# A change to a kernel

A Trainium2 kernel in raw Bass. Each change is traced through the code before it is run; then its result is given, and at the end why.

## The inputs

From the reference program:

~~~python
D_MODEL = 1024
BATCH = 1
SEQ = 512
DEPTH = 1
SSM_HEADS = 16
SSM_HEAD_DIM = 64
SSM_WIDTH = SSM_HEADS * SSM_HEAD_DIM
SSM_GROUPS = 2
SSM_STATE = 128
CONV_WIDTH = 4
CHUNK = 128
CONV_DIM = SSM_WIDTH + 2 * SSM_GROUPS * SSM_STATE
ATT_HEADS = 16
ATT_HEAD_DIM = 64
ATT_WIDTH = ATT_HEADS * ATT_HEAD_DIM
Q_BLOCK = 128
MIX_WIDTH = SSM_WIDTH + ATT_WIDTH
D_FF = 4 * D_MODEL
SPLITS = [SSM_WIDTH,
          SSM_WIDTH + CONV_DIM,
          SSM_WIDTH + CONV_DIM + SSM_HEADS,
          SSM_WIDTH + CONV_DIM + SSM_HEADS + ATT_WIDTH,
          SSM_WIDTH + CONV_DIM + SSM_HEADS + 2 * ATT_WIDTH,
          SSM_WIDTH + CONV_DIM + SSM_HEADS + 3 * ATT_WIDTH]
IN_COLS = SPLITS[-1] + ATT_HEADS
DEEPNORM_ALPHA = (2.0 * DEPTH) ** 0.25
DEEPNORM_BETA = (8.0 * DEPTH) ** -0.25
LN_EPS = 1e-5
RMS_EPS = 1e-5
CHUNK_2 = 64
N_PREV_CHUNKS = 8
BAND = N_PREV_CHUNKS + 1
D_MIX = D_MODEL
HEAD_DIM = 64
ATTN_WIDTH = D_MIX // 2
N_ATTN_HEADS = ATTN_WIDTH // HEAD_DIM
CONV_K = 3
def setup_inputs(seed=0):
    out = dict(first_inputs(seed))
    for name, value in second_inputs(seed + 1).items():
        if name != "x":
            out[name + "_2"] = value
    return out
def setup_inputs(seed=0):
    import zlib
    import numpy as np
    out = dict(_drawn_inputs(seed))
    spreads = {}
    factors = {'b_ada': 2.808,
     'conv_b': 8.0,
     'ssm_norm_w': 2.728,
     'ln1_b': 4.015,
     'ln2_b': 4.179,
     'q_norm_g_2': 8.0,
     'k_norm_g_2': 8.0,
     'rel_bias_2': 8.0}
    for name, (base, spread) in spreads.items():
        noise = np.random.default_rng([zlib.crc32(name.encode()), seed]).standard_normal(out[name].shape)
        drawn = base * np.exp(spread * noise) if base else spread * noise
        out[name] = __import__('jax').numpy.asarray(drawn.astype(out[name].dtype))
    for name, factor in factors.items():
        out[name] = (out[name] * factor).astype(out[name].dtype)
    return out
~~~

## The kernel

This version passes the check below. Parts that the changes do not touch are left out, as marked.

~~~python
from contextlib import ExitStack
import numpy as np
import concourse.bass as bass
from concourse import mybir
F32 = mybir.dt.float32
F32R = mybir.dt.float32r
ALU = mybir.AluOpType
ACT = mybir.ActivationFunctionType
AX = mybir.AxisListType.X
P = 128
S = 512
D = 1024
TB = S // P
KT = D // P
# ... lines 15 to 25 left out
FF = 4096
QUARTERS = FF // D
# ... lines 28 to 34 left out
U_XBC = 1
# ... lines 36 to 41 left out
U_WO2 = U_WO1 + 4
U_FF1 = U_WO2 + 4
QK_UNITS = tuple(range(U_QK, U_QK + 2)) + tuple(range(U_QK1, U_QK1 + 6))
U_QKV2 = U_FF1 + 8 * QUARTERS
U_CP = U_QKV2 + 6
U_WO3 = U_CP + 4
U_FF2 = U_WO3 + 4
UNITS = U_FF2 + 8 * QUARTERS
# ... lines 50 to 54 left out
N_FF1 = (6, 2)
N_QKV2 = (N_FF1[0] + 2 * QUARTERS, N_FF1[1] + 2 * QUARTERS)
N_WO3 = (N_QKV2[0] + 2, N_QKV2[1] + 1)
N_FF2 = (N_WO3[0] + 1, N_WO3[1] + 1)
P_WO2 = 1
P_FF1 = P_WO2 + 2
# ... lines 61 to 73 stand in the diff
XS_ORDER = (8, 9, 0, 2, 4, 6, 1, 3, 5, 7)
SSM_BANKS = (0, 1, 2, 3, 4, 5, 0, 1)
ADA_COL = 256
PT_BANKS = ((7, 2, 3), (1, 2, 3))
# ... lines 78 to 90 left out
        self.eng, self.sem, self.n, self.extra = eng, sem, 0, 0
# ... lines 92 to 95 left out
    def enter(self, i, per, first=0):
        self.start, self.per, self.extra = self.n, per, i * per - first * per
# ... lines 98 to 100 left out
def build(nc, x, c, w_ada, b_ada, w_in, conv_w, conv_b, dt_bias, a_log, d_skip, ssm_norm_w, f_bias,
# ... lines 102 to 104 left out
    with ExitStack() as ctx:
        def sb(name, shape, dt=F32):
            return ctx.enter_context(nc.sbuf_tensor(name, shape, dt))
        def sem(name):
            return ctx.enter_context(nc.semaphore(name))
        bank = [ctx.enter_context(nc.psum_tensor(f"bank{b}", [P, 512], F32)) for b in range(8)]
        raw = sb("raw", [P, 2, 2048])
        w_hi = sb("w_hi", [P, 2, 2048], F32R)
        w_lo = sb("w_lo", [P, 2, 2048], F32R)
# ... lines 114 to 116 left out
        a_hi, a_lo = [None] * 2, [None] * 2
        for n in (1, 0):
            a_hi[n], a_lo[n] = sb(f"a_hi{n}", [P, KT, S], F32R), sb(f"a_lo{n}", [P, KT, S], F32R)
        tmp = sb("tmp", [P, 2, S])
# ... lines 121 to 155 left out
        x1 = view(14336, TB, D)
        row = view(18432, 4, D)
        rl = view(0, 2, S)
        qkv2 = view(4096, 3, TB, 512)
# ... lines 160 to 168 left out
        ident = sb("ident", [P, P])
# ... lines 170 to 180 left out
        mod = sb("mod", [P, 80])
# ... lines 182 to 185 left out
        st = sb("st", [P, 16])
# ... lines 187 to 189 left out
        mv = sb("mv", [P, TB, 2])
        nhalf = sb("nhalf", [P, 64])
# ... lines 192 to 197 left out
        V_BADA, V_CONVW, V_CONVB, V_SSM = 0, 48, 96, 108
# ... lines 199 to 201 left out
        landed = [sem("landed0"), sem("landed1")]
        dt_hi_made, dt_made, x0_lo = sem("dt_hi_made"), sem("dt_made"), sem("x0_lo")
        w_hi_made, w_lo_made, ticks = sem("w_hi_made"), sem("w_lo_made"), sem("ticks")
        evac = [sem("evac0"), sem("evac1")]
        even_done = sem("even_done")
        turned = sem("turned")
        tile_made, a_hi_made, a_lo_made = sem("tile_made"), sem("a_hi_made"), sem("a_lo_made")
# ... lines 209 to 230 left out
        inv_made, inv_out, inv_in = sem("inv_made"), sem("inv_out"), sem("inv_in")
        band_hi, band_lo = sem("band_hi"), sem("band_lo")
        square_made, square_added, square_mm = sem("square_made"), sem("square_added"), sem("square_mm")
        s_mm, mx_made, p_made = sem("s_mm"), sem("mx_made"), sem("p_made")
# ... lines 235 to 241 stand in the diff
        rel_raw, ext_made = sem("rel_raw"), sem("ext_made")
        ext_out, rel_in, rel_made, pool_in = sem("ext_out"), sem("rel_in"), sem("rel_made"), sem("pool_in")
        rel_flip, bias_made = sem("rel_flip"), sem("bias_made")
        m_made, m_mm, out_sent = sem("m_made"), sem("m_mm"), sem("out_sent")
# ... lines 246 to 254 left out
        block = ctx.enter_context(nc.Block())
# ... lines 256 to 264 left out
        def pairs_loaded(u0):
            return sum(u <= u0 and u % 2 == u0 % 2 for u in QK_UNITS)
# ... lines 267 to 272 left out
        def own(half):
            return slice(HD * half, HD * half + HD)
        def other(half):
            return slice(HD - HD * half, P - HD * half)
        def by_query(features, side):
            return features.rearrange("p (q n) -> p q n", q=TB)[:, (slice(0, 4, 3), slice(1, 3))[side]]
# ... lines 279 to 284 stand in the diff
            return att[:, h // 2] if h < 16 else att2[:, h // 2 % 2]
        band_q, band_k = a_hi[1][:, 0:4].bitcast(F32), a_lo[1][:, 0:4].bitcast(F32)
        dt_hi = a_hi[1][:, 0].rearrange("p (k n) -> p k n", k=KT)
        dt_lo = a_lo[1][:, 0].rearrange("p (k n) -> p k n", k=KT)
        @block.sync
        def _(sp):
            def load(i, per, u0, src, k, split=True):
                if split and not (isinstance(i, int) and i * per + u0 < 3):
                    sp.wait_ge(w_lo_made, at(i, per, u0 - 1))
                sp.dma_start(raw[:, u0 % 2].rearrange("p (k n) -> p k n", k=k), src).then_inc(landed[u0 % 2], 16)
            def columns(i, per, u0, w, col, split=True):
                load(i, per, u0, w[:, :, bass.ds(col, 256)], 8, split)
# ... lines 297 to 337 left out
            def feed_forward(u0, w1, w2):
                with sp.Fori(0, QUARTERS) as i:
                    for b in range(4):
                        columns(i, 8, u0 + b, w1, at(i, D, 256 * b))
                    for b in range(4):
                        rows(i, 8, u0 + 4 + b, w2, at(i, 8, 4 * (b % 2)), 512 * (b // 2))
# ... lines 344 to 392 left out
        def _(pool):
            link = Link(pool, pool_link)
            def constants():
# ... lines 396 to 412 left out
                pool.memset(nhalf[:], -0.5).then_inc(consts, 1)
# ... lines 414 to 417 left out
            def inv_root(n, src, dst, scale, eps, signal, o=0):
                link(pool.tensor_scalar(st2[:, o:o + n], src, scale, eps, ALU.mult, ALU.add))
                pool.tensor_tensor(dst, st2[:, o:o + n], nhalf[:, 0:n], ALU.pow).then_inc(signal, 1)
            def head_root(n):
                pool.wait_ge(qk_sq, n + 1)
                part = head_rs[:, 32 * n:32 * n + 32]
                inv_root(32, part, part, 1.0 / HD, EPS2, qk_rs, 32 * n)
# ... lines 425 to 437 stand in the diff
            def save_rows():
                pool.wait_ge(scanned, 5)
                pool.dma_start(acs_d, dtf[0:16, 1, :]).then_inc(acs_out, 16)
                hi_part, rest = dtf[32:48, 3, :], dtf[32:48, 4, :]
                pool.wait_ge(w_lo_made, U_XBC + 5)
                pool.tensor_copy(hi_part.bitcast(F32R), dtf[32:48, 1, :]).then_inc(cum_hi, 1)
                pool.wait_ge(cum_hi, 1)
                pool.tensor_tensor(rest.bitcast(F32R), dtf[32:48, 1, :], hi_part, ALU.subtract).then_inc(cum_hi, 1)
                pool.wait_ge(cum_hi, 2)
                pool.dma_start(ncum_d[0], hi_part.bitcast(F32R)).then_inc(cum_out, 16)
                pool.dma_start(ncum_d[1], rest.bitcast(F32R)).then_inc(cum_out, 16)
# ... lines 449 to 490 left out
            def relative_mask():
                pool.wait_ge(rel_in, 32)
                pool.memset(relt[0:64, 0, :, 0:64], NEG).then_inc(rel_made, 1)
# ... lines 494 to 496 left out
            for part in range(4):
                if part % 2 == 0:
                    pool.wait_ge(w_hi_made, 1 + part // 2)
                cols = slice(512 * part, 512 * part + 512)
                ins = pool.tensor_tensor(w_lo[:, U_XBC % 2, cols], raw[:, U_XBC % 2, cols], w_hi[:, U_XBC % 2, cols].bitcast(F32), ALU.subtract)
# ... lines 502 to 516 left out
            def add_squares(pair):
                pool.wait_ge(square_made, pair + 1)
                if pair == 1:
                    ins = pool.tensor_tensor(square_sum, tmp[:, 0], tmp[:, 1], ALU.add)
                else:
                    pool.wait_ge(square_added, pair - 1)
                    ins = pool.tensor_tensor(square_sum, square_sum, tmp[:, pair % 2], ALU.add)
                ins.then_inc(square_added, 1)
# ... lines 525 to 537 left out
            lo(U_WO2)
            lo(U_WO2 + 1)
            rms_root(1, RMS_EPS)
            lo(U_WO2 + 2)
            load_row(1, ln1_g)
# ... lines 543 to 552 stand in the diff
                    for b in range(8):
                        lo(u0 + b + 2, i, 8)
# ... lines 555 to 573 stand in the diff
                pool.wait_ge(cp_read, 5 + n)
                link(pool.tensor_tensor(z, z, y, ALU.mult))
                link(pool.tensor_scalar(y, z, v1[:, V_CW2 + 4 + n:V_CW2 + 5 + n], None, ALU.mult))
                for lag in (1, 2):
                    w = v1[:, V_CW2 + 4 - 2 * lag + n:V_CW2 + 5 - 2 * lag + n]
                    link(pool.tensor_scalar(part[:, lag:], z[:, 0:S - lag], w, None, ALU.mult))
                    link(pool.tensor_tensor(y[:, lag:], y[:, lag:], part[:, lag:], ALU.add))
            def gate_conv(n):
                pool.wait_ge(cp_read, 7 + n)
                pool.wait_ge(a_lo_made, T_MIX + 2 + n)
                pool.tensor_tensor(tmp[:, 0], cp[:, 4 + n], cp[:, n], ALU.mult).then_inc(tile_made, 1)
            for u in range(U_CP, U_WO3):
# ... lines 586 to 595 left out
            pool.tensor_tensor(st[:, 12:16], st[:, 4:8], st[:, 4:8], ALU.mult).then_inc(r2_made, 1)
            feed_forward(U_FF2, 6)
        @block.scalar
        def _(act):
            link = Link(act, act_link)
            def hi(u0, i=0, per=0, late=0):
                act.wait_ge(landed[u0 % 2], at(i, 8 * per, 16 * (u0 // 2 + u0 % 2 + pairs_loaded(u0))))
                if not (isinstance(i, int) and i * per + u0 < 3):
                    act.wait_ge(ticks, at(i, 2 * per, 2 * u0 - 2 + late))
                act.activation(w_hi[:, u0 % 2], raw[:, u0 % 2], ACT.Copy).then_inc(w_hi_made, 1)
            def turned_hi(r0, buf, k, b, scale, bias=None):
                act.wait_ge(turned, r0 + k + 1)
                if bias is None:
                    act.activation(a_hi[buf][:, k], bank[b][:], ACT.Copy, scale=scale).then_inc(a_hi_made, 1)
# ... lines 610 to 616 stand in the diff
                    act.wait_ge(a_hi_made, t0 + k + 1)
                    if t0 + k >= 2:
                        act.wait_ge(a_lo_made, t0 + k - 1)
                    act.activation(tmp[:, k % 2], a_hi[buf][:, k].bitcast(F32), ACT.Identity, scale=-1.0, bias=bias(k)).then_inc(tile_made, 1)
                for k in range(KT):
                    turned_hi(r0, buf, k, k, scale(k), bias(k))
# ... lines 623 to 630 stand in the diff
                for t in range(TB):
                    act.wait_ge(after, n(t))
                    act.activation(junk, src[:, t], ACT.Square, accum_out=st[:, t:t + 1]).then_inc(y_sq, 1)
                    act.wait_ge(y_sq, 4 * turn + t + 1)
            def probabilities(h, src, dst):
                act.wait_ge(mx_made, h + 1)
                for q in range(TB):
                    n = (q + 1) * P
                    act.activation(dst[:, QO[q]:QO[q] + n], src(q), ACT.Exp, bias=mxs[:, h % 2, q:q + 1],
# ... lines 640 to 645 left out
            def fetch_inverse(h):
# ... lines 647 to 649 left out
                dst = inv_row if h < 16 else inv_row2
# ... lines 651 to 668 left out
            def feed_forward(u0, m0, n0, i, units):
                for b in range(2):
                    for j in range(4):
                        if j == 2:
                            hi(u0 + 2 * b + 2, i, 8)
                        elif b and j == 0:
                            hi(u0 + 3, i, 8)
                        k = 4 * b + j
                        act.wait_ge(ticks, at(i, 16, 2 * (u0 + 2 * b) + j + 1))
                        act.wait_ge(tile_made, at(i, 8, m0 + k - 1))
                        act.activation(rl[:, k % 2], bank[4 * b + j][:], ACT.Relu).then_inc(evac[b], 1)
                        act.wait_ge(evac[b], at(i, 8, 4 * n0[b] + j + 1))
                        act.activation(a_hi[1][:, k], rl[:, k % 2], ACT.Square).then_inc(a_hi_made, 1)
                for b in range(5, units):
                    hi(u0 + b, i, 8)
# ... lines 684 to 717 left out
            def copy_xs(m):
                b = XS_ORDER[m]
                act.wait_ge(xs_t, m + 1)
                dst = xs[:, b // 2, 512 * (b % 2):512 * (b % 2) + 512] if b < 8 else \
# ... lines 722 to 744 left out
            for n in range(CT):
                q = XBC_ORDER[n]
                act.wait_ge(ticks, 2 * U_XBC + n + 1)
                act.activation(xbc[:, q], bank[XBC_BANK[n % 4]][:], ACT.Identity, scale=v0[:, V_CONVW + 3 * CT + q:V_CONVW + 3 * CT + q + 1],
                               bias=v0[:, V_CONVB + q:V_CONVB + q + 1]).then_inc(tap_made, 1)
# ... lines 750 to 778 left out
            def split_hi(n, b):
# ... lines 780 to 783 left out
                for half in range(2):
                    first, second = (k_pair if n % 2 else q_pair)(pair, half)
# ... lines 786 to 811 left out
            def wo1_tile(n):
# ... lines 813 to 817 left out
                act.activation(yacc[:, t, 512 * half:512 * half + 512], bank[n % 2][:], ACT.Copy,
                               scale=st[:, 4 + t:5 + t]).then_inc(yacc_read, 1)
# ... lines 820 to 870 left out
            act.activation(st[:, 0:4], bank[2][:, 0:4], ACT.Copy).then_inc(y_sq, 4)
            act.wait_ge(ticks, 2 * U_WO1 + 7)
            hi(U_WO2)
            act.wait_ge(ticks, 2 * U_WO1 + 8)
            for n in (6, 7):
                wo1_tile(n)
            hi(U_WO2 + 1)
# ... lines 878 to 903 stand in the diff
            act.wait_ge(rel_flip, 1)
            for n in range(2):
                for half in range(2):
                    act.activation(relt[:, 1 - n, 4 * half:4 * half + 4].rearrange("p s k -> p (s k)"), bank[REL_BANKS[n][half]][:], ACT.Copy)\
                        .then_inc(bias_made, 1)
            hi(U_CP + 2)
            for n, band in enumerate((band_q, band_k)):
# ... lines 911 to 913 left out
            def mix_hi(j):
                act.wait_ge(tile_made, M_MIX + j + 1)
                act.activation(a_hi[1][:, MIX_K[j]], tmp[:, 0], ACT.Copy).then_inc(a_hi_made, 1)
            def band_high(pair):
                act.wait_ge(o_made, 16 + 2 * pair + 2)
                act.activation(a_hi[1][:, pair], att2[:, pair % 2], ACT.Copy).then_inc(band_hi, 1)
# ... lines 920 to 950 left out
            feed_forward(U_FF2, M_HID2, N_FF2, QUARTERS - 1, 8)
        @block.vector
        def _(dve):
            link = Link(dve, dve_link)
            def tile_lo(t0, m0, buf, k, i=0, per=0):
                dve.wait_ge(a_hi_made, at(i, per, t0 + 1))
                dve.tensor_tensor(a_lo[buf][:, k], tmp[:, m0 % 2], a_hi[buf][:, k].bitcast(F32), ALU.subtract)\
                    .then_inc(a_lo_made, 1)
            def tmp_free(t0, i=0, per=0):
                if not (isinstance(i, int) and i * per + t0 < 2):
                    dve.wait_ge(a_lo_made, at(i, per, t0 - 1))
            def split_affine(m0, buf, scale):
# ... lines 963 to 968 stand in the diff
                    dve.scalar_tensor_tensor(a_lo[buf][:, k0 + k], bank[banks[k]][:], scale(k), a_hi[buf][:, k0 + k].bitcast(F32),
                                             ALU.mult, ALU.subtract).then_inc(a_lo_made, 1)
            def maxima(h, src):
                if h:
                    dve.wait_ge(mx_made, h)
                for q in range(TB):
                    ins = dve.reduce_max(rinv[:, 0, q:q + 1], src(q), AX)
                link(ins)
# ... lines 977 to 990 left out
            def att_low(pair):
                dve.wait_ge(a_hi_made, T_ATT + pair + 1)
                dve.scalar_tensor_tensor(a_lo[0][:, pair], att[:, pair], v1[:, V_ATT + pair:V_ATT + pair + 1],
                                         a_hi[0][:, pair].bitcast(F32), ALU.mult, ALU.subtract).then_inc(a_lo_made, 1)
            def band_low(pair):
                dve.wait_ge(band_hi, pair + 1)
                dve.tensor_tensor(a_lo[1][:, pair], att2[:, pair % 2], a_hi[1][:, pair].bitcast(F32), ALU.subtract).then_inc(band_lo, 1)
            def half_stats(t, half):
                ins = dve.bn_stats(stat[:, 2 * t + half], x1[:, t, 512 * half:512 * half + 512])
                if half:
                    link(ins)
                    link(dve.bn_aggr(mv[:, t], stat[:, 2 * t:2 * t + 2].rearrange("p a b -> p (a b)")))
                    dve.tensor_scalar(mv[:, t, 1:2], mv[:, t, 1:2], LN_EPS, None, ALU.add).then_inc(ln_var, 1)
# ... lines 1004 to 1017 stand in the diff
                    dve.tensor_tensor(x1[:, t], x1[:, t], row[:, 2], ALU.add).then_inc(ln_made, 1)
            def wait_row(u0, p0, t, i=0, u_per=0, p_per=0):
                if t % 2 == 0:
                    dve.wait_ge(even_done, at(i, 2 * p_per, 2 * p0 + t // 2 + 1))
                else:
                    dve.wait_ge(ticks, at(i, 2 * u_per, 2 * u0 + 3 + t // 2))
            def feed_forward(u0, t0, m0, n0, p0, i, add):
                for b in range(2):
                    for j in range(4):
                        k = 4 * b + j
                        dve.wait_ge(evac[b], at(i, 8, 4 * n0[b] + j + 1))
                        tmp_free(t0 + k, i, 8)
                        dve.tensor_tensor(tmp[:, k % 2], rl[:, k % 2], rl[:, k % 2], ALU.mult).then_inc(tile_made, 1)
                        dve.wait_ge(tile_made, at(i, 8, m0 + k + 1))
                        tile_lo(t0 + k, m0 + k, 1, k, i, 8)
                for b in range(2):
                    for t in range(TB):
                        wait_row(u0 + 4 + 2 * b, p0 + b, t, i, 8, 2)
                        dve.wait_ge(evac[b], at(i, 8, 4 * (n0[b] + 1) + t))
                        add(b, t, slice(512 * b, 512 * b + 512))
            def weigh(acc, src, before, signal, middle=None, between=None):
# ... lines 1039 to 1041 left out
                for k in range(1, KT):
# ... lines 1043 to 1046 left out
                    ins = dve.scalar_tensor_tensor(acc, src(k), cact[:, k:k + 1], acc, ALU.mult, ALU.add)
# ... lines 1048 to 1054 left out
            def start():
# ... lines 1056 to 1067 left out
                for half in range(2):
                    cols = slice(1024 * half, 1024 * half + 1024)
# ... lines 1070 to 1079 left out
            def softplus(part):
# ... lines 1081 to 1099 left out
                else:
# ... lines 1101 to 1106 left out
                    for ch in range(TB):
                        cols = slice(ch * P, ch * P + P)
# ... lines 1109 to 1112 left out
            def convolve(n):
                q = XBC_ORDER[n]
                dve.wait_ge(tap_made, n + 1)
                for lag in (1, 2, 3):
                    w = V_CONVW + (3 - lag) * CT + q
                    ins = dve.scalar_tensor_tensor(xbc[:, q, lag:], bank[XBC_BANK[n % 4]][:, 0:S - lag], v0[:, w:w + 1],
# ... lines 1119 to 1137 left out
            def ssd():
# ... lines 1139 to 1160 left out
                for ch in range(TB):
# ... lines 1162 to 1169 left out
                    if ch:
                        for g in range(2):
                            part = slice(512 * g, 512 * g + 512)
                            d = e[:, 0, 8 * g:8 * g + 8].unsqueeze(2).broadcast_to([P, 8, HD])
                            ins = dve.tensor_tensor(by_head(off[:, part]), by_head(bank[2 + g][:]), d, ALU.mult)
                        link(ins)
                        link(dve.tensor_tensor(yc, off, yc, ALU.add))
                    for g in range(2):
                        part = slice(512 * g, 512 * g + 512)
                        dve.tensor_tensor(yc[:, part], bank[g][:], yc[:, part], ALU.add).then_inc(y_made, 1)
                    if ch < TB - 1:
                        if ch:
                            link(dve.tensor_tensor(by_head(prev), by_head(prev), per_head(e[:, 1]), ALU.mult))
                        for g in range(2):
                            part = slice(512 * g, 512 * g + 512)
# ... lines 1185 to 1224 left out
            def window_sums(n):
                src, at_ = cp[:, 6 + n], 0
                for lag in (1, 2) if n == 0 else (1, 2, 4, 8):
                    dst = cp[:, at_]
# ... lines 1229 to 1231 left out
            def pooling(n):
                u = cp[:, 6 + n]
                for po, place, w in ((0, 0, 2 if n == 0 else 8), (64, 1, 4 if n == 0 else 16)):
# ... lines 1235 to 1237 left out
                    ins = dve.scalar_tensor_tensor(u[h, 16:], cp[h, place, 16:], 1.0 / w, u[h, 16:], ALU.mult, ALU.subtract)
# ... lines 1239 to 1304 left out
            for t in range(TB):
                ins = dve.tensor_tensor(yacc[:, t], yacc[:, t], row[:, 0], ALU.mult)
            link(ins)
            dve.wait_ge(xre_in, 16)
            for t in range(TB):
                link(dve.scalar_tensor_tensor(yacc[:, t], xre[:, t], ALPHA, yacc[:, t], ALU.mult, ALU.add))
            dve.wait_ge(rs_made, 2)
            dve.wait_ge(g_made, 2)
            for half in range(2):
                for t in range(TB):
                    part = slice(512 * half, 512 * half + 512)
# ... lines 1316 to 1345 stand in the diff
            dve.wait_ge(ln_made, 4)
            for b in range(2):
                dve.wait_ge(evac[b], 4 * (N_FF1[b] + 2 * (QUARTERS - 1)))
            for t in range(TB):
# ... lines 1350 to 1357 stand in the diff
            def read_cp(n):
                dve.wait_ge(rrow_made, 1)
                dve.wait_ge(ticks, 2 * U_CP + n + 1)
                dve.tensor_tensor(cp[:, CP_ORDER[n]], bank[CP_BANKS[n % 2]][:], tmp[:, 1], ALU.mult).then_inc(cp_read, 1)
# ... lines 1362 to 1415 left out
            for half in range(2):
                for t in range(TB):
                    part = x1[:, t, 512 * half:512 * half + 512]
# ... lines 1419 to 1428 left out
        def _(pe):
            def three(out_, hi_a, lo_a, hi_b, lo_b, start, stop):
                pe.matmul(out_, hi_a, hi_b, start=start, stop=False)
                pe.matmul(out_, hi_a, lo_b, start=False, stop=False)
                return pe.matmul(out_, lo_a, hi_b, start=False, stop=stop)
# ... lines 1434 to 1463 left out
            def row_half(u0, b, s, act_buf, kk0, first, final, wait=None, i=0, per=0, ready=None):
# ... lines 1465 to 1467 left out
                for m, (k, t) in enumerate(order):
                    kk = kk0 + k
                    if wait and t == 0:
                        pe.wait_ge(a_lo_made, wait(kk))
                    if ready is not None and t == 0:
                        pe.wait_ge(ready, kk + 1)
                    a = slice(P * t, P * t + P)
                    w = slice(512 * k, 512 * k + 512)
                    last = three(bank[4 * s + t][:], a_hi[act_buf][:, kk, a], a_lo[act_buf][:, kk, a],
                                 w_hi[:, slot, w], w_lo[:, slot, w], first and k == 0, final and k == 3)
                    if m % 8 == 7:
                        last.then_inc(ticks, 1)
                    elif b == 1 and m % 8 == 3:
                        last.then_inc(even_done, 1)
            def row_pair(u0, s, n_use, act_buf, t0=None, i=0, per=0, uses=0, tstep=0):
                if n_use:
                    pe.wait_ge(evac[s], at(i, 4 * uses, 4 * n_use))
# ... lines 1485 to 1509 stand in the diff
                for n in (2 * d, 2 * d + 1):
                    if b == 0:
                        if d:
# ... lines 1513 to 1515 left out
                    for k in range(4):
                        a, w, kk = slice(P * (n % 4), P * (n % 4) + P), slice(512 * k, 512 * k + 512), 4 * b + k
                        last = three(bank[n % 2][:], a_hi[1][:, kk, a], a_lo[1][:, kk, a],
                                     w_hi[:, u % 2, w], w_lo[:, u % 2, w], kk == 0, kk == KT - 1)
                last.then_inc(ticks, 1)
# ... lines 1521 to 1527 left out
            def turn(src, n=KT, first=0, banks=range(KT)):
# ... lines 1529 to 1613 left out
            def products():
                pe.wait_ge(conv_act, 4)
                for b in range(2):
                    for k in range(4):
                        t, g = 2 * b + k // 2, k % 2
                        part = slice(P * t, P * t + P)
# ... lines 1620 to 1767 left out
            wo1_half(3, 1)
            pe.wait_ge(g_made, 4)
            pe.wait_ge(o_made, 16)
            pe.wait_ge(y_sq, 8)
# ... lines 1772 to 1788 stand in the diff
            for t in range(TB):
                last = pe.matmul(bank[4][:, P * t:P * t + P], st[:, 4 + t:5 + t].broadcast_to([P, P]), ident[:], start=True, stop=True)
            last.then_inc(rrow_mm, 1)
            pe.wait_ge(evac[0], 4 * N_WO3[0])
            def cp_tile(n):
                column_tile(U_CP + n // 2, n % 2, 0, bank[CP_BANKS[n % 2]][:])
            def cp_part(n, k0, k1):
                if k0 == 0:
                    if n % 2 == 0:
                        pe.wait_ge(w_lo_made, U_CP + n // 2 + 1)
                    if n in (4, 5):
                        pe.wait_ge(tile_made, M_MIX + n - 3)
# ... lines 1801 to 1804 left out
                if k1 == KT:
                    last.then_inc(ticks, 1)
# ... lines 1807 to 1879 left out
            pe.wait_ge(evac[1], 4 * N_FF2[1])
            turn(x1, 4, 0, N3_BANKS)
            row_half(U_WO3 + 2, 1, 0, 1, 0, False, True)
            pe.wait_ge(a_lo_made, T_N3 + 4)
            for t in range(TB):
                pe.wait_ge(evac[0], 4 * N_WO3[0] + t + 1)
                for k in range(4, KT):
# ... lines 1887 to 1893 stand in the diff
        "w_mlp1_2", "w_mlp2_2"]
def kernel(**inputs):
    import numpy as _np
    import concourse.bacc as _bacc
# ... lines 1898 to 1909 left out
~~~

## The check

Each version is built for the chip and then run in the instruction-level simulator with its race detector on. The run must end, and the outputs must be finite and agree with the reference within bounds. A version can fail by a data race, a semaphore race, a deadlock, NaN or inf, wrong values, a read of memory that it has not written, or a refusal by the build. The simulator fills memory that was never written with NaN and refuses most reads of bytes that still belong to an earlier tile. The race detector takes semaphore waits and drains, with what follows from them, as order. Queue order serves between TensorE's matmuls and transposes, except in the row-tile case below; on another engine it does not order a compute instruction's write after an earlier compute instruction's read, whatever the distance. It also counts as data races, when nothing orders them, two engines on one PSUM bank and 32-partition quadrant, reads included; two matmuls from different row tiles of one tiling mode into one bank and quadrant; and two Pool instructions in which different Q7 cores both read or both write the same 16 partitions, the cores being counted from each operand's start partition. A wait on an engine's compute instruction covers its earlier compute instructions. Most reads of SBUF or PSUM bytes last written under another tensor's name are refused, padding included.

## Change 1, to the kernel above

~~~diff
--- before.py
+++ after.py
@@ -61,13 +61,14 @@
 P_WO3 = P_FF1 + 2 * QUARTERS + 3
 P_FF2 = P_WO3 + 2
 T_H, T_SSM, T_ATT, T_X1 = 0, 8, 16, 24
-T_HID1 = 32
+T_HID1 = T_X1 + 16
 T_N2 = T_HID1 + 32
-T_MIX = T_N2 + 8
+T_MIX = T_N2 + 16
 T_N3 = T_MIX + 4
 T_HID2 = T_N3 + 8
-M_H, M_X1, M_HID1, M_N2, M_MIX, M_HID2 = 0, 8, 16, 48, 56, 60
-R_H, R_SSM, R_X1, R_N2, R_N3 = 0, 8, 16, 24, 32
+M_H, M_X1, M_HID1, M_N2, M_MIX, M_HID2 = 0, 8, 24, 56, 72, 76
+R_H, R_SSM, R_X1, R_N2, R_N3 = 0, 8, 16, 32, 48
+LN_ITEMS = [(pair, 4 * half + k) for half in range(2) for pair in range(2) for k in range(4)]
 XS_BANKS = (4, 5)
 XBC_BANK = (1, 2, 3, 0)
 XBC_ORDER = (8, 9, 10, 11, 0, 1, 2, 3, 4, 5, 6, 7)
@@ -235,7 +236,7 @@
         pt_t, pt_made, o_mm, o_made = sem("pt_t"), sem("pt_made"), sem("o_mm"), sem("o_made")
         rows_in, g_mm, g_made, xre_in, acc0 = sem("rows_in"), sem("g_mm"), sem("g_made"), sem("xre_in"), sem("acc0")
         cp_read, rrow_mm, rrow_made, r2_made, xhat_made = sem("cp_read"), sem("rrow_mm"), sem("rrow_made"), sem("r2_made"), sem("xhat_made")
-        ln_shift, xhat_last = sem("ln_shift"), sem("xhat_last")
+        ln_shift, xhat_last, lo_part = sem("ln_shift"), sem("xhat_last"), sem("lo_part")
         ln_var, ln_rs, ln_made, sum_made = sem("ln_var"), sem("ln_rs"), sem("ln_made"), sem("sum_made")
         band_in = [sem("band_in0"), sem("band_in1")]
         qk_sq, qk_rs, qk_made, q2_t, q2_made = sem("qk_sq"), sem("qk_rs"), sem("qk_made"), sem("q2_t"), sem("q2_made")
@@ -279,6 +280,12 @@
         def inverse_rows(h, side):
             rows_ = (inv_row if h < 16 else inv_row2)[own(h % 2)]
             return rows_.rearrange("p (n q) -> p q n", q=TB)[:, (slice(0, 4, 3), slice(1, 3))[side]]
+        def tokens(pair):
+            return slice(256 * pair, 256 * pair + 256)
+        def turned_item(pair, k):
+            return bank[4 + 2 * pair + k % 2][:, 256 * (k % 4 // 2):256 * (k % 4 // 2) + 256]
+        def rest_item(j):
+            return tmp[:, j // 2 % 2, 256 * (j % 2):256 * (j % 2) + 256]
         def value_out(side):
             return bank[3][own(side), 256:512].rearrange("p (q n) -> p q n", q=2)
         def att_pair(h):
@@ -425,13 +432,27 @@
             def rms_root(turn, eps):
                 pool.wait_ge(y_sq, 4 * turn + 4)
                 inv_root(4, st[:, 0:4], st[:, 4:8], 1.0 / D, eps, rs_made)
-            def ln_root(turn):
-                for t in range(TB):
-                    pool.wait_ge(ln_var, 4 * turn + t + 1)
-                    pool.tensor_tensor(st[:, 8 + t:9 + t], mv[:, t, 1:2], nhalf[:, 0:1], ALU.pow).then_inc(ln_rs, 1)
-            def lo(u0, i=0, per=0):
+            def ln_root(turn, t):
+                pool.wait_ge(ln_var, 4 * turn + t + 1)
+                pool.tensor_tensor(st[:, 8 + t:9 + t], mv[:, t, 1:2], nhalf[:, 0:1], ALU.pow).then_inc(ln_rs, 1)
+            def both_parts(u0):
+                pool.wait_ge(landed[u0 % 2], 16 * (u0 // 2 + u0 % 2 + pairs_loaded(u0)))
+                pool.wait_ge(ticks, 2 * u0 - 2)
+                for part in range(4):
+                    cols = slice(512 * part, 512 * part + 512)
+                    ins = pool.tensor_copy(w_hi[:, u0 % 2, cols], raw[:, u0 % 2, cols])
+                    if part == 0:
+                        ins.then_inc(w_hi_made, 1)
+                        pool.wait_ge(w_hi_made, u0 + 1)
+                    else:
+                        link(ins)
+                    ins = pool.tensor_tensor(w_lo[:, u0 % 2, cols], raw[:, u0 % 2, cols], w_hi[:, u0 % 2, cols].bitcast(F32), ALU.subtract)
+                    ins.then_inc(lo_part if part < 3 else w_lo_made, 1)
+            def lo(u0, i=0, per=0, turn=None):
                 pool.wait_ge(w_hi_made, at(i, per, u0 + 1))
                 for part in range(4):
+                    if part == 3 and turn is not None:
+                        ln_root(turn, 0)
                     cols = slice(512 * part, 512 * part + 512)
                     last = pool.tensor_tensor(w_lo[:, u0 % 2, cols], raw[:, u0 % 2, cols], w_hi[:, u0 % 2, cols].bitcast(F32), ALU.subtract)
                 last.then_inc(w_lo_made, 1)
@@ -543,10 +564,10 @@
             load_row(2, ln1_b)
             pool_weights()
             lo(U_WO2 + 3)
-            lo(U_WO2 + 4)
-            ln_root(0)
-            pool.wait_ge(xhat_last, 2)
-            lo(U_FF1 + 1)
+            lo(U_WO2 + 4, turn=0)
+            for t in range(1, TB):
+                ln_root(0, t)
+            both_parts(U_FF1 + 1)
             pool.memset(yacc, 0.0).then_inc(acc0, 1)
             def feed_forward(u0, n_last):
                 with pool.Fori(0, QUARTERS - 1) as i:
@@ -555,19 +576,20 @@
                 for b in range(n_last):
                     lo(u0 + 8 * (QUARTERS - 1) + b + 2)
             relative_tiles()
-            feed_forward(U_FF1, 7)
-            ln_root(1)
-            pool.wait_ge(xhat_last, 4)
-            relative_mask()
-            lo(U_QKV2 + 1)
+            feed_forward(U_FF1, 6)
+            lo(U_QKV2, turn=1)
+            for t in range(1, TB):
+                ln_root(1, t)
             load_row(1, ln2_g)
             load_row(2, ln2_b)
+            both_parts(U_QKV2 + 1)
+            relative_mask()
             lo(U_QKV2 + 2)
             rms_root(2, EPS2)
             lo(U_QKV2 + 3)
+            lo(U_QKV2 + 4)
             head_root(0)
-            for u in range(U_QKV2 + 4, U_CP):
-                lo(u)
+            lo(U_QKV2 + 5)
             head_root(1)
             def short_conv(n):
                 z, y, part = cp[:, 2 + n], cp[:, 4 + n], view(1536, S)
@@ -610,7 +632,7 @@
                 else:
                     act.activation(a_hi[buf][:, k], bank[b][:], ACT.Identity, scale=scale, bias=bias).then_inc(a_hi_made, 1)
             def normalize(turn, t):
-                act.wait_ge(ln_shift, 3 * turn + t + 1)
+                act.wait_ge(ln_shift, 2 * turn + t + 1)
                 act.activation(x1[:, t], x1[:, t], ACT.Identity, scale=st[:, 8 + t:9 + t], bias=st2[:, 4 + t:5 + t]).then_inc(xhat_made, 1)
             def turned_affine(r0, t0, buf, scale, bias):
                 def rest(k):
@@ -623,8 +645,21 @@
                     if k:
                         rest(k - 1)
                 rest(KT - 1)
-            def read_rows(u0, s, dst, scale=None):
-                for t in range(TB):
+            def affine_items(r0, t0, scale, bias, js):
+                def rest(j):
+                    pair, k = LN_ITEMS[j]
+                    act.wait_ge(a_hi_made, t0 + j + 1)
+                    act.wait_ge(a_lo_made, t0 + max(j - 3, 0))
+                    act.activation(rest_item(j), a_hi[0][:, k, tokens(pair)].bitcast(F32), ACT.Identity, scale=-1.0, bias=bias(k)).then_inc(tile_made, 1)
+                for j in js:
+                    pair, k = LN_ITEMS[j]
+                    act.wait_ge(turned, r0 + j // 4 * 4 + 3 + j % 2)
+                    if j % 4 >= 2:
+                        act.wait_ge(a_lo_made, t0 + j - 1)
+                    act.activation(a_hi[0][:, k, tokens(pair)], turned_item(pair, k), ACT.Identity, scale=scale(k), bias=bias(k)).then_inc(a_hi_made, 1)
+                    rest(j)
+            def read_rows(u0, s, dst, scale=None, ts=range(TB)):
+                for t in ts:
                     act.wait_ge(ticks, 2 * u0 + 3 + t // 2)
                     act.activation(dst(t), bank[4 * s + t][:], ACT.Copy, scale=scale(t) if scale else 1.0).then_inc(evac[s], 1)
             def squares(turn, src, junk, after, n):
@@ -878,26 +913,30 @@
             hi(U_WO2 + 2)
             hi(U_WO2 + 3)
             hi(U_WO2 + 4)
-            for t in range(TB - 1):
+            for t in range(2):
                 normalize(0, t)
-            hi(U_FF1 + 1)
-            turned_affine(R_X1, T_X1, 0, lambda k: mod[:, 48 + k:49 + k], lambda k: mod[:, 56 + k:57 + k])
+            affine_items(R_X1, T_X1, lambda k: mod[:, 48 + k:49 + k], lambda k: mod[:, 56 + k:57 + k], range(16))
             with act.Fori(0, QUARTERS - 1) as i:
                 feed_forward(U_FF1, M_HID1, N_FF1, i, 10)
             feed_forward(U_FF1, M_HID1, N_FF1, QUARTERS - 1, 9)
-            for t in range(TB - 1):
+            for t in range(2):
                 normalize(1, t)
-            hi(U_QKV2 + 1)
-            turned_affine(R_N2, T_N2, 0, lambda k: mod[:, 64 + k:65 + k], lambda k: mod[:, 72 + k:73 + k])
+            for js in (range(12), range(12, 16)):
+                affine_items(R_N2, T_N2, lambda k: mod[:, 64 + k:65 + k], lambda k: mod[:, 72 + k:73 + k], js)
+                if js[0] == 0:
+                    act.wait_ge(w_hi_made, U_QKV2 + 2)
+                    hi(U_QKV2 + 2)
             junk = view(10240, D)
-            hi(U_QKV2 + 2)
             squares(2, x1, junk, ln_made, lambda t: 4 + t + 1)
+            hi(U_QKV2 + 3)
             act.wait_ge(rs_made, 3)
             for n in range(3):
                 if n:
-                    hi(U_QKV2 + 2 * n + 1)
                     hi(U_QKV2 + 2 * n + 2)
-                read_rows(U_QKV2 + 2 * n, n % 2, lambda t: qkv2[:, n, t], lambda t: st[:, 4 + t:5 + t])
+                for pair in range(2):
+                    if n == 1 and pair:
+                        hi(U_QKV2 + 5)
+                    read_rows(U_QKV2 + 2 * n, n % 2, lambda t: qkv2[:, n, t], lambda t: st[:, 4 + t:5 + t], (2 * pair, 2 * pair + 1))
             act.wait_ge(rrow_mm, 1)
             act.activation(tmp[:, 1], bank[4][:], ACT.Copy).then_inc(rrow_made, 1)
             hi(U_CP + 1)
@@ -963,6 +1002,10 @@
                 for k in range(KT):
                     dve.wait_ge(tile_made, m0 + k + 1)
                     dve.scalar_tensor_tensor(a_lo[buf][:, k], bank[k][:], scale(k), tmp[:, k % 2], ALU.mult, ALU.add).then_inc(a_lo_made, 1)
+            def split_item(j, m0, scale):
+                pair, k = LN_ITEMS[j]
+                dve.wait_ge(tile_made, m0 + j + 1)
+                dve.scalar_tensor_tensor(a_lo[0][:, k, tokens(pair)], turned_item(pair, k), scale(k), rest_item(j), ALU.mult, ALU.add).then_inc(a_lo_made, 1)
             def split_turned(t0, buf, scale, banks, k0=0):
                 for k in range(len(banks)):
                     dve.wait_ge(a_hi_made, t0 + k + 1)
@@ -1004,14 +1047,24 @@
             def shift(turn, t):
                 dve.wait_ge(ln_rs, 4 * turn + t + 1)
                 dve.scalar_tensor_tensor(st2[:, 4 + t:5 + t], mv[:, t, 0:1], -1.0, st[:, 8 + t:9 + t], ALU.mult, ALU.mult).then_inc(ln_shift, 1)
-            def normalize_last(turn):
-                t = TB - 1
-                dve.wait_ge(ln_rs, 4 * turn + TB)
-                for half in range(2):
-                    part = x1[:, t, 512 * half:512 * half + 512]
-                    dve.tensor_scalar(part, part, mv[:, t, 0:1], st[:, 8 + t:9 + t], ALU.subtract, ALU.mult).then_inc(xhat_last, 1)
+            def normalize_half(turn, t, half):
+                dve.wait_ge(ln_rs, 4 * turn + t + 1)
+                part = x1[:, t, 512 * half:512 * half + 512]
+                dve.tensor_scalar(part, part, mv[:, t, 0:1], st[:, 8 + t:9 + t], ALU.subtract, ALU.mult).then_inc(xhat_last, 1)
+            def last_tokens(turn, m0, scale):
+                split_item(0, m0, scale)
+                half_stats(TB - 1, 1)
+                split_item(1, m0, scale)
+                normalize_half(turn, 2, 0)
+                normalize_half(turn, 3, 0)
+                split_item(2, m0, scale)
+                split_item(3, m0, scale)
+                normalize_half(turn, 2, 1)
+                normalize_half(turn, 3, 1)
+                for j in range(4, 16):
+                    split_item(j, m0, scale)
             def gain(turn):
-                dve.wait_ge(turned, (R_X1, R_N2)[turn] + 8)
+                dve.wait_ge(turned, (R_X1, R_N2)[turn] + 16)
                 dve.wait_ge(rows_in, 32 * turn + 32)
                 for t in range(TB):
                     link(dve.tensor_tensor(x1[:, t], x1[:, t], row[:, 1], ALU.mult))
@@ -1316,30 +1369,31 @@
                     wait_row(U_WO2 + 2 * half, P_WO2 + half, t)
                     dve.scalar_tensor_tensor(x1[:, t, part], bank[4 * half + t][:], st[:, 4 + t:5 + t], row[:, 0, part],
                                              ALU.mult, ALU.mult).then_inc(evac[half], 1)
-                    if half and t >= 2:
-                        shift(0, 2 * t - 4)
+                    if half and t == 2:
+                        shift(0, 1)
                     dve.wait_ge(evac[half], 4 * N_WO2[half] + t + 1)
                     dve.tensor_tensor(x1[:, t, part], x1[:, t, part], yacc[:, t, part], ALU.add).then_inc(sum_made, 1)
-                    if half and t == 2:
-                        shift(0, 1)
+                    if half and t == 1:
+                        shift(0, 0)
                     dve.wait_ge(sum_made, 4 * half + t + 1)
-                    half_stats(t, half)
-            normalize_last(0)
-            split_affine(M_X1, 0, lambda k: mod[:, 48 + k:49 + k])
+                    if not half or t < TB - 1:
+                        half_stats(t, half)
+            last_tokens(0, M_X1, lambda k: mod[:, 48 + k:49 + k])
             gain(0)
             dve.wait_ge(acc0, 1)
             def accumulate(b, t, part):
                 dve.tensor_tensor(yacc[:, t, part], bank[4 * b + t][:], yacc[:, t, part], ALU.add).then_inc(evac[b], 1)
             def accumulate_last(b, t, part):
                 dve.tensor_tensor(x1[:, t, part], bank[4 * b + t][:], row[:, 3, part], ALU.mult).then_inc(evac[b], 1)
-                if b and t >= 2:
-                    shift(1, 2 * t - 4)
+                if b and t == 2:
+                    shift(1, 1)
                 dve.wait_ge(evac[b], 4 * (N_FF1[b] + 2 * QUARTERS - 1) + t + 1)
                 dve.tensor_tensor(x1[:, t, part], x1[:, t, part], yacc[:, t, part], ALU.add).then_inc(sum_made, 1)
-                if b and t == 2:
-                    shift(1, 1)
+                if b and t == 1:
+                    shift(1, 0)
                 dve.wait_ge(sum_made, 8 + 4 * b + t + 1)
-                half_stats(t, b)
+                if not b or t < TB - 1:
+                    half_stats(t, b)
             with dve.Fori(0, QUARTERS - 1) as i:
                 feed_forward(U_FF1, T_HID1, M_HID1, N_FF1, P_FF1, i, accumulate)
             dve.wait_ge(g_made, 4)
@@ -1350,8 +1404,7 @@
                 link(dve.tensor_tensor(yacc[:, t], yacc[:, t], row[:, 3], ALU.mult))
                 link(dve.scalar_tensor_tensor(yacc[:, t], x1[:, t], ALPHA, yacc[:, t], ALU.mult, ALU.add))
             feed_forward(U_FF1, T_HID1, M_HID1, N_FF1, P_FF1, QUARTERS - 1, accumulate_last)
-            normalize_last(1)
-            split_affine(M_N2, 0, lambda k: mod[:, 64 + k:65 + k])
+            last_tokens(1, M_N2, lambda k: mod[:, 64 + k:65 + k])
             gain(1)
             pool_counts()
             head_norm()
@@ -1485,25 +1538,76 @@
                 for b in range(2):
                     wait = None if t0 is None else lambda kk: at(i, tstep, t0 + kk + 1)
                     row_half(u0, b, s, act_buf, 4 * b, b == 0, b == 1, wait, i, per)
-            def turn_blocks(turn, n0):
-                def block(t, half):
+            def turn_pair(turn, pair, half):
+                for t in (2 * pair, 2 * pair + 1):
+                    if half == 0:
+                        if pair == 0:
+                            pe.wait_ge(xhat_made, 2 * turn + t + 1)
+                        else:
+                            pe.wait_ge(xhat_last, 4 * turn + t - 1)
+                    elif pair:
+                        pe.wait_ge(xhat_last, 4 * turn + t + 1)
                     for k in range(4 * half, 4 * half + 4):
-                        last = pe.transpose(bank[k][:, P * t:P * t + P], x1[:, t, P * k:P * k + P], ident[:])
-                        if t == TB - 1:
+                        last = pe.transpose(turned_item(pair, k)[:, P * (t % 2):P * (t % 2) + P], x1[:, t, P * k:P * k + P], ident[:])
+                        if t % 2:
                             last.then_inc(turned, 1)
+            def turn_behind(turn, t0, n0, j):
+                if j == 1:
+                    pe.wait_ge(evac[1], 4 * n0[1])
+                    turn_pair(turn, 1, 0)
+                elif j == 3:
+                    pe.wait_ge(a_lo_made, t0 + 4)
+                    turn_pair(turn, 0, 1)
+                elif j == 7:
+                    turn_pair(turn, 1, 1)
+            def first_turned(turn, n0):
+                pe.wait_ge(evac[1], 4 * n0[1] - 2)
+                turn_pair(turn, 0, 0)
                 pe.wait_ge(evac[0], 4 * n0[0])
-                for t in range(2):
-                    pe.wait_ge(xhat_made, 3 * turn + t + 1)
-                    block(t, 0)
-                pe.wait_ge(evac[1], 4 * n0[1])
-                for t in range(2):
-                    block(t, 1)
-                pe.wait_ge(xhat_made, 3 * turn + 3)
-                block(2, 0)
-                block(2, 1)
+            def wait_part(u0, turn, part):
+                if part < 3:
+                    pe.wait_ge(lo_part, 3 * turn + part + 1)
+                else:
+                    pe.wait_ge(w_lo_made, u0 + 1)
+            def first_columns():
+                first_turned(0, N_FF1)
                 for half in range(2):
-                    pe.wait_ge(xhat_last, 2 * turn + half + 1)
-                    block(TB - 1, half)
+                    for n0 in (0, 2):
+                        u = U_FF1 + n0 // 2
+                        if half == 0 and n0 == 0:
+                            pe.wait_ge(w_lo_made, u + 1)
+                        for j in range(8 * half, 8 * half + 8):
+                            pair, k = LN_ITEMS[j]
+                            if n0 == 0:
+                                pe.wait_ge(a_lo_made, T_X1 + j + 1)
+                            elif pair == 0 and k % 2 == 0:
+                                wait_part(u, 0, k // 2)
+                            for n in (n0, n0 + 1):
+                                w = slice(256 * k + P * (n % 2), 256 * k + P * (n % 2) + P)
+                                last = three(bank[n][:, tokens(pair)], w_hi[:, u % 2, w], w_lo[:, u % 2, w],
+                                             a_hi[0][:, k, tokens(pair)], a_lo[0][:, k, tokens(pair)], j == 0, j == 15)
+                                if j == 15:
+                                    last.then_inc(ticks, 1)
+                            if n0 == 0:
+                                turn_behind(0, T_X1, N_FF1, j)
+            def first_rows():
+                first_turned(1, N_QKV2)
+                for j, (pair, k) in enumerate(LN_ITEMS):
+                    u = U_QKV2 + k // 4
+                    if j == 0:
+                        pe.wait_ge(w_lo_made, u + 1)
+                    elif k >= 4 and pair == 0:
+                        wait_part(u, 1, k - 4)
+                    pe.wait_ge(a_lo_made, T_N2 + j + 1)
+                    for t in (2 * pair, 2 * pair + 1):
+                        a, w = slice(P * t, P * t + P), slice(512 * (k % 4), 512 * (k % 4) + 512)
+                        last = three(bank[t][:], a_hi[0][:, k, a], a_lo[0][:, k, a], w_hi[:, u % 2, w], w_lo[:, u % 2, w],
+                                     k == 0, k == KT - 1)
+                        if k % 4 == 3 and t % 2:
+                            last.then_inc(ticks, 1)
+                        elif k == 7:
+                            last.then_inc(even_done, 1)
+                    turn_behind(1, T_N2, N_QKV2, j)
             def wo1_half(d, b):
                 u = U_WO1 + 2 * (d // 2) + b
                 pe.wait_ge(w_lo_made, u + 1)
@@ -1772,17 +1876,18 @@
             pe.wait_ge(yacc_read, 8)
             row_pair(U_WO2, 0, N_WO2[0], 0, T_ATT)
             row_pair(U_WO2 + 2, 1, N_WO2[1], 0)
-            turn_blocks(0, N_FF1)
-            def feed_forward(u0, t_act, t0, n0):
-                with pe.Fori(0, QUARTERS) as i:
-                    for b in range(2):
+            def feed_forward(u0, t_act, t0, n0, i, first=False):
+                for b in range(2):
+                    if first and b == 0:
+                        first_columns()
+                    else:
                         column_pair(u0 + 2 * b, b, n0[b], 0, t_act if b == 0 else None, i=i, per=8, uses=2)
-                    for b in range(2):
-                        row_pair(u0 + 4 + 2 * b, b, n0[b] + 1, 1, t0 if b == 0 else None, i=i, per=8, uses=2, tstep=8)
-            feed_forward(U_FF1, T_X1, T_HID1, N_FF1)
-            turn_blocks(1, N_QKV2)
-            pe.wait_ge(a_lo_made, T_N2 + 4)
-            row_pair(U_QKV2, 0, N_QKV2[0], 0, T_N2)
+                for b in range(2):
+                    row_pair(u0 + 4 + 2 * b, b, n0[b] + 1, 1, t0 if b == 0 else None, i=i, per=8, uses=2, tstep=8)
+            feed_forward(U_FF1, None, T_HID1, N_FF1, 0, True)
+            with pe.Fori(1, QUARTERS) as i:
+                feed_forward(U_FF1, None, T_HID1, N_FF1, i)
+            first_rows()
             row_pair(U_QKV2 + 2, 1, N_QKV2[1], 0)
             row_pair(U_QKV2 + 4, 0, N_QKV2[0] + 1, 0)
             pe.wait_ge(evac[1], 4 * N_WO3[1])
@@ -1887,7 +1992,8 @@
                     last = pe.transpose(bank[N3_BANKS[k]][:, P * t:P * t + P], x1[:, t, P * k:P * k + P], ident[:])
                     if t == TB - 1:
                         last.then_inc(turned, 1)
-            feed_forward(U_FF2, T_N3, T_HID2, N_FF2)
+            with pe.Fori(0, QUARTERS) as i:
+                feed_forward(U_FF2, T_N3, T_HID2, N_FF2, i)
 _INS = ["x", "c", "w_ada", "b_ada", "w_in", "conv_w", "conv_b", "dt_bias", "a_log", "d_skip", "ssm_norm_w", "f_bias",
         "attn_norm_w", "w_out", "ln1_g", "ln1_b", "w_ff_in", "w_ff_out", "ln2_g", "ln2_b", "norm1_g_2", "w_in_2",
         "q_norm_g_2", "k_norm_g_2", "rel_bias_2", "conv_w_2", "pool_w_2", "pool_scale_2", "w_out_2", "norm2_g_2",
~~~

### Trace

1. Hunks in order.
 - Constants: T_X1 and T_N2 get 16 items each (T_HID1=40, T_N2=72, T_MIX=88, T_N3=92). M_HID1=24, M_N2=56, M_MIX=72, M_HID2=76. R_N2=32, R_N3=48. LN_ITEMS is new.
 - Semaphore `lo_part` is new.
 - Helpers `tokens`, `turned_item` (banks 4-7, 256-column halves) and `rest_item` (four 256-column slots of `tmp`).
 - Pool: `ln_root` per tile, `both_parts` (w_hi and w_lo by Pool), `lo(turn=)`, and a new order around U_FF1+1 and U_QKV2.
 - ACT: `normalize` counts 2 per turn, `affine_items`, `read_rows` by pairs, and moved `hi` calls.
 - DVE: `split_item`, `normalize_half`, `last_tokens`, `gain` at +16, and moved `shift`.
 - PE: `turn_pair`, `turn_behind`, `first_columns`, `first_rows`; the first quarter is peeled and the rest is `Fori(1, QUARTERS)`.

2. Constants. X1 adds 16 to each of a_hi_made, a_lo_made, tile_made and turned: 24+16=40, 8+16=24, 16+16=32. HID1 adds 32: 72 and 56. N2 adds 16: 88, 72 and 48. MIX keeps 4, giving 92 and 76. All agree with the new values.

3. Item order. `LN_ITEMS` gives j = 8*half + 4*pair + k%4. PE runs turn_pair as (0,0), (1,0), (0,1), (1,1), four `turned` increments each, at odd t. ACT waits `r0 + j // 4 * 4 + 3 + j % 2`. For j=0 that is r0+3: k=0, 1 and 2 are complete, so bank 4 (k=0 and k=2) has no write left. For j=1 it is r0+4, so bank 5 is complete. For j=15 it is r0+16. This closes.

4. Can ACT and DVE meet on one bank? Item 0 sits in bank 4, item 1 in bank 5, item 2 in bank 4 again. ACT at j=2 waits a_lo_made t0+1, so DVE's read of item 0 is complete; j=3 waits t0+2. Item 4 goes to bank 6, where DVE has nothing earlier of this turn. j=6 waits t0+5. PE refills banks 4 and 5 for half 1 after `pe.wait_ge(a_lo_made, t0 + 4)`. It refills 6 and 7 after j=7, by which point t0+8 was waited for. No two engines share a bank.

5. Do the first transposes hit banks that DVE still reads? Turn 0 waits evac[1] ≥ 6, which is 4 plus t=0 and t=1 of WO2's second half, so banks 4 and 5 are free. Turn 1 waits 38 of 40. Banks 6 and 7 wait for 8 and 40 in `turn_behind` at j=1. Banks 0-3 wait evac[0] ≥ 24 and 56. The following column pair on banks 4-7 only asks evac[1] ≥ 8, but PE has by then waited a_lo_made T_X1+16, so every turned item was read. Closed likewise for `row_pair(U_QKV2 + 2, 1, ...)`.

6. Accumulation. In `first_columns`, start is true only for j==0, on columns 0-255 of bank n. Columns 256-511 first come at j=4 with no start. The Trainium skill's PSUM page says that the first matmul clears the bits of the whole 2 KiB bank over the quadrants written, so j=4's first matmul overwrites and later ones add. The output spans 128 partitions, hence all quadrants. Transposes clear bits only in banks 4-7. stop stays false for pair 0; that page says `last_mm` has no observable effect on hardware, and the last matmul in each bank, at j=15, has stop true. `first_rows` has one start per bank t at k=0.

7. `tmp` slots. rest(j) writes slot j%4 and waits a_lo_made t0+j-3, which is item j-4 done. At j=0 it waits t0, 24 or 72, so all previous splits are over. Afterwards HID1 k=0 writes tmp[:,0], last read by items 12 and 13, and waits a_lo_made 39 (items 0-14). k=1 waits 40. Closed.

8. DVE and PE chain, turn 0. DVE half 1: t=0 stats give ln_var 1; t=1 runs shift(0,0) behind ln_rs 1; t=2 runs shift(0,1) behind ln_rs 2. Pool yields ln_rs 1 inside `lo(U_WO2 + 4, turn=0)` before part 3, needing ln_var 1 besides that call's wait on `w_hi_made`. ACT normalizes tiles 0 and 1 (ln_shift 1, 2). PE waits xhat_made 1 and 2 and turns (0,0). DVE does split 0, then stats of tile 3 (ln_var 4), split 1, then the halves of tiles 2 and 3 (xhat_last 1, 2). PE at j=1 has consumed a_lo T_X1+2 and then waits xhat_last 1 and 2; DVE's next split, item 2, needs nothing from that turn. xhat_last 3 and 4 follow split 3; PE needs them at j=7. ACT's items 4-7 need only the turn made at j=1. No cycle. Turn 1 has the same shape, with counts 5-8 for ln_var, ln_rs and xhat_last.

9. In-place `normalize_half`: x1's earlier reader is bn_stats on DVE itself, and queue order does not cover write after read. half_stats(t, 1) ends in `link(ins)`, which also covers the half-0 read, and ln_rs t+1 follows ln_var. Closed. `gain` waits for all 16 turned items before overwriting x1.

10. `both_parts`. Pool waits landed by the same count as `hi`, and ticks 2*u0-2, which retires unit u0-2 in both w_hi and w_lo. Each copy is waited for before its subtraction: by w_hi_made for part 0, by link for the others. PE's lo_part p+1 therefore covers w_hi and w_lo of part p. Parts hold 512 columns: two k of the 256-wide layout, waited for at even k as k//2; one k of the 512-wide layout, as k-4. lo_part runs 1-3, then 4-6; the fourth part uses w_lo_made u+1. The F32R outputs match existing Pool forms.

11. Is w_hi_made, now raised by Pool as well as ACT, ordered? Before Pool's increment, `lo(U_WO2 + 4)` or `lo(U_QKV2)` waited for ACT's. After it, ACT's hi(U_FF1+2) waits ticks 2*U_FF1+2. PE raises those at j=15 of n0=0, after half 0 of n0=2 waited for lo_part 1. In the second case tick 2*U_QKV2+2 comes at j=7, before any lo_part wait, so ticks alone would not do. `act.wait_ge(w_hi_made, U_QKV2 + 2)` stands there and closes it.

12. Ticks. `first_columns` raises four at j=15, n=0..3 in order, as ACT's per-bank waits expect. `first_rows` raises at j=3, 7 (unit U_QKV2 retired), 11 and 15, with even_done at t=0 and t=2 of k=7. read_rows' 2*u0+3 arrives when banks 0 and 1 are complete and PE moves to 2 and 3. Totals are 4 and 2.

13. Pool after turn 1. load_row now precedes both_parts; its body is left out. Rows 1 and 2 were read by gain(0), which precedes ln_var 8 on DVE, and Pool has waited for that. The yacc memset is behind ln_var 4, hence behind DVE's last yacc add. hi(U+3) is before `rs_made, 3`, hi(U+4) before rows n=1, hi(U+5) after pair 0 with ticks 2U+8 from units U+2 and U+3. PE needs lo(U+3) for these, and Pool issues it before lo(U+4). PE's unit U+4 needs lo(U+4), which precedes head_root(0). No cycle.

14. Peeled loop: i=0 uses plain integers. Fori(1, 4) gives at(i, 8, ...) offsets 8, 16 and 24, and slot parity is unchanged by 8. FF2 has its own Fori(0, QUARTERS).

15. Weighing. No printed line yields a fault. The riskiest new access is Pool's share of w_hi and w_hi_made at U_QKV2+1, closed by ACT's explicit wait on w_hi_made in step 11. Remaining doubt lies in load_row and relative_tiles, whose bodies are left out. The forecast is a pass.

Verdict before the run: it passes the check (chance of passing: 80 in 100).

### Result

The version passed the check. It also gave the right result on a Trainium2 chip.

## Why change 1 passed

A near version failed with a semaphore race:

~~~text
SemaphoreRace: Activation (I-1911) increments semaphore 105:w_hi_made from 33 to 34 and is not ordered after Pool (I-674)'s wait for it >= 33, which can be met by Pool (I-672) (incremented it to 33) and also by this update: on hardware the wait may pass after either.
~~~

From that version to this one:

~~~diff
--- before.py
+++ after.py
@@ -442,5 +442,5 @@
                     cols = slice(512 * part, 512 * part + 512)
                     ins = pool.tensor_copy(w_hi[:, u0 % 2, cols], raw[:, u0 % 2, cols])
-                    if part == 3:
+                    if part == 0:
                         ins.then_inc(w_hi_made, 1)
                         pool.wait_ge(w_hi_made, u0 + 1)
@@ -925,4 +925,5 @@
                 affine_items(R_N2, T_N2, lambda k: mod[:, 64 + k:65 + k], lambda k: mod[:, 72 + k:73 + k], js)
                 if js[0] == 0:
+                    act.wait_ge(w_hi_made, U_QKV2 + 2)
                     hi(U_QKV2 + 2)
             junk = view(10240, D)
~~~

The easiest place to break was `w_hi_made`: this change lets Pool raise it in `both_parts`, while ACT's `hi` raises it for the units just before and after.

The message's numbers place the near fault. `U_QKV2 = U_FF1 + 8 * QUARTERS` lies 32 above `U_FF1`, so a wait for 33 (`u0 + 1`) can only belong to `both_parts(U_FF1 + 1)`. ACT's increment to 34 is then that of the next unit, `hi(U_FF1 + 2)`.

That `hi` waits for ticks `2 * U_FF1 + 2`. PE raises them at j=15 of n0=0, after the half 0 trip of n0=2 has waited for `lo_part` 1 and 2. With `if part == 3`, Pool's increment and wait come after both of those signals, so nothing orders ACT's increment behind either. With `if part == 0`, the wait stands before the subtraction that raises `lo_part` 1. The chain Pool, PE, `ticks`, ACT then closes.

At `U_QKV2 + 1` that chain is missing: ticks `2 * U_QKV2 + 2` are complete at j=7 of `first_rows`, and the first `lo_part` wait is at j=8. The added `act.wait_ge(w_hi_made, U_QKV2 + 2)` puts ACT behind Pool's increment. Either edit alone was not run. The rule is that an increment which a wait did not count, but which could meet that wait in place of one it counted, must be ordered behind that wait or behind the increments it counted.

The trace in hindsight. The forecast was right. Step 11 decided it. It asked about Pool and ACT both raising `w_hi_made`, closed the first turn through `lo_part` 1 and `ticks`, and showed that the second turn needs ACT's explicit wait because its ticks come at j=7. Step 10 supplied the other half: the wait at part 0 stands before the first `lo_part` increment. Step 9 misdescribes `half_stats(t, 1)`: it does not end in `link(ins)`, since `bn_aggr` and the raise of `ln_var` follow. The recounted totals agree: T_N3=92, M_HID2=76, evac waits of 6, 24, 38 and 56, and, in `first_rows`, 4 `ticks` and 2 `even_done`.

Step 13 left `load_row` open and step 15 added `relative_tiles`, because both bodies are left out. The simulator pass settles those doubts for the checker, and the separate chip run gave the right result.

To carry over. When a second engine begins to raise a shared counting semaphore, check for each of its waits that the other engine's next increment is ordered behind it or behind the increment it waits for, and trace that chain separately for every call site.
